# A change to a kernel

A Trainium2 kernel in raw Bass. Each change is traced through the code before it is run; then its result is given, and at the end why.

## The inputs

From the reference program:

~~~python
D_MODEL = 1024
BATCH = 1
SEQ = 256
DEPTH = 2
DEC_BATCH = 8
DEC_SEQ = 4
PAST_LEN = 1024
PAGE_SIZE = 128
HG_HEADS = 4
HG_DIM = 128
HG_WIDTH = HG_HEADS * HG_DIM
SSM_HEADS = 8
SSM_HEAD_DIM = 64
SSM_WIDTH = SSM_HEADS * SSM_HEAD_DIM
SSM_GROUPS = 2
SSM_STATE = 128
SSM_CONV = 4
SSM_CONV_DIM = SSM_WIDTH + 2 * SSM_GROUPS * SSM_STATE
ATT_WINDOWS = (128, 512, 2048)
ATT_DILATIONS = (1, 4, 16)
ATT_N_GROUPS = 3
ATT_HEADS = 4
ATT_HEAD_DIM = 64
ATT_WIDTH = ATT_HEADS * ATT_HEAD_DIM
ATT_KEYS = 128
ATT_BLOCK = 128
ATT_SCALE = ATT_HEAD_DIM ** -0.5
SCAN_CHUNK = 64
OFF_HG = 0
OFF_SSM = OFF_HG + 4 * HG_WIDTH
OFF_ATT = OFF_SSM + SSM_WIDTH + SSM_CONV_DIM + SSM_HEADS
OFF_GATE = OFF_ATT + ATT_N_GROUPS * 3 * ATT_WIDTH
N_IN = OFF_GATE + 3 * D_MODEL
D_FF = 11 * D_MODEL // 4
N_EXPERTS = 8
TOP_K = 2
D_FF_EXPERT = 7 * D_MODEL // 2
N_DENSE = (DEPTH + 1) // 2
N_MOE = DEPTH // 2
EPS = 1e-6
kernel_name = 'hybrid_hgrn2_ssd_dilated_decoder_step'
~~~

The reference program's inputs, by name, type and shape:

~~~text
x_prompt: float32 [1, 256, 1024]
x_sample: float32 [8, 4, 1024]
state_hgrn: float32 [2, 8, 4, 128, 128]
state_ssm: float32 [2, 8, 8, 64, 128]
state_conv: float32 [2, 8, 3, 1024]
cache_kv_w128: float32 [2, 8, 128, 2, 4, 64]
cache_kv_w512: float32 [2, 8, 512, 2, 4, 64]
cache_kv_w2048: float32 [2, 8, 1024, 2, 4, 64]
w_in: float32 [2, 1024, 8968]
mix_norm: float32 [2, 1024]
hgrn_lb_logits: float32 [2, 512]
hgrn_norm: float32 [2, 128]
ssm_conv_w: float32 [2, 4, 1024]
ssm_conv_b: float32 [2, 1024]
ssm_dt_bias: float32 [2, 8]
ssm_a_log: float32 [2, 8]
ssm_d: float32 [2, 8]
ssm_norm: float32 [2, 512]
att_q_norm: float32 [2, 3, 64]
att_k_norm: float32 [2, 3, 64]
w_out_hgrn: float32 [2, 512, 1024]
w_out_ssm: float32 [2, 512, 1024]
w_out_att: float32 [2, 256, 1024]
w_o: float32 [2, 1024, 1024]
ffn_norm: float32 [2, 1024]
w_ffn_up: float32 [1, 1024, 5632]
w_ffn_down: float32 [1, 2816, 1024]
w_router: float32 [1, 1024, 8]
w_moe_up: float32 [1, 8, 1024, 7168]
w_moe_down: float32 [1, 8, 3584, 1024]
~~~

## The kernel

This version passes the check below. Parts that the changes do not touch are left out, as marked.

~~~python
from contextlib import ExitStack
import concourse.bass as bass
from concourse import mybir
F32 = mybir.dt.float32
I32 = mybir.dt.int32
U32 = mybir.dt.uint32
ALU = mybir.AluOpType
ACT = mybir.ActivationFunctionType
AX = mybir.AxisListType
P = 128
D = 1024
KT = D // P
# ... lines 13 to 15 left out
DEPTH = 2
HH, SH, AH = 4, 8, 4
AG = 3
# ... lines 19 to 31 left out
N_IN = OFF_ATT + AG * 3 * 256 + 3 * D
BLK = [(0, 128), (128, 128), (256, 32)]
# ... lines 34 to 53 left out
NKEY = 128 + 4 * 128 + 4 * 64 + AG * TS
# ... lines 55 to 72 left out
def hybrid_decoder(nc, x_prompt, x_sample, state_hgrn, state_ssm, state_conv, cache_kv_w128, cache_kv_w512,
# ... lines 74 to 79 left out
    with ctx:
        def sb(name, shape, dt=F32):
            return ctx.enter_context(nc.sbuf_tensor(name, shape, dt))
        def sem(name):
            return ctx.enter_context(nc.semaphore(name))
# ... lines 85 to 89 left out
        xT = sb("xT", [P, KT, T])
# ... lines 91 to 94 left out
        def view(base, at, *shape):
            n = 1
            for s in shape:
                n *= s
            v = base[:, at:at + n]
            if len(shape) == 2:
                v = v.rearrange("p (a b) -> p a b", a=shape[0])
            elif len(shape) == 3:
                v = v.rearrange("p (a b c) -> p a b c", a=shape[0], b=shape[1])
# ... lines 104 to 156 left out
        kvtok = view(arena, 0, 3, AG, 512)
# ... lines 158 to 161 left out
        qxz = view(arena, 14592, AG, 4, P)
        kv_rows = view(small, 0, NKEY)
        qxs = view(small, NKEY, AG, 4, 32)
# ... lines 165 to 167 left out
        pTn = view(arena, 9216 + 9 * P, AG, P)
        om = [view(over, 2304 + 512 * i, 2, 256) for i in range(2)]
        assert 14592 + AG * 4 * P == 16128 and NKEY + AG * P <= 1400
# ... lines 171 to 177 left out
        xrow = [xT[:, :, :].rearrange("p k t -> p (k t)")[:, D * b:D * b + D] for b in range(2)]
# ... lines 179 to 204 left out
        rcount = arena[0:1, 10308:10312]
        wr = view(arena, 10768, KT, NEXP)
        rounds = arena[0:1, 10312:10313].bitcast(I32)
        rstd = arena[:, 10836:10836 + T]
        assert 10836 + T <= MOE0
        sc = [view(arena, 16128, 1, 384), view(arena, 16512, 2, 384)]
        PT = [view(arena, 17280, 1, 384), view(arena, 17664, 2, 384)]
        ident = sb("ident", [P, P])
        ones = sb("ones", [P, P])
        pairs = sb("pairs", [P, P])
        lmask = sb("lmask", [P, 7, P])
        causal = sb("causal", [P, P])
        scausal = sb("scausal", [TS, DB, DS])
        seqm = sb("seqm", [TS, DB])
        halfm = sb("halfm", [P, DB // 2])
        fourth = sb("fourth", [P, SH])
        own_row = sb("own_row", [P, 2, 4 * DS])
        amask = sb("amask", [P, 2, 3 * P])
        smask = sb("smask", [P, P])
        rmask = sb("rmask", [P, DS])
        nmask = sb("nmask", [P, AG * TS])
        hmask = sb("hmask", [P, 2 * AH])
        tmask = sb("tmask", [P, 2 * DS])
        reset = sb("reset", [P, T])
        iota = sb("iota", [P, P])
        steps = sb("steps", [P, 5 * T])
        dts = steps[0:SH, :].rearrange("p (i t) -> p i t", i=5)
        hg = [view(arena, 2688, TT, KT, 32), view(steps, 0, TT, KT, 32)]
        last_cols = [view(arena, 10368, T), view(arena, 10368 + T, T), view(steps, KT * CAP, T)]
        kb_far = [v[:, 5:7, :] for v in whole] + [view(steps, 0, 2, 256), view(over, 1280, 2, 256)]
        vecs = sb("vecs", [P, DEPTH, V_N])
        lb = sb("lb", [P, DEPTH, 2, 4])
        hv = sb("hv", [SH, DEPTH, 3])
        wdt = sb("wdt", [P, KT, SH])
        dskip = sb("dskip", [P, DEPTH, 4])
        ep = sb("ep", [P, 4, TS])
        col = sb("col", [P, 40])
        eps = sb("eps", [P, 1])
        lbe = sb("lbe", [P, DEPTH, 4])
        bank = [ctx.enter_context(nc.psum_tensor(f"bank{i}", [P, 512], F32)) for i in range(8)]
        signals = {name: sem(name) for name in PER | FFN_PER}
        raised = dict.fromkeys(PER | FFN_PER, 0)
        def at(name, L, k=1):
            return signals[name], L * PER[name] + k
        def at_norm(name, L, which, k=1):
            if which == 0:
                return at(name, L, k)
            return signals[FFN_NAME[name]], k
        def norm_signal(name, which):
            return FFN_NAME[name] if which else name
        FFN_NAME = dict(x_gained="f_gained", x_squared="f_squared", x_summed="f_summed", rstd_ready="f_rstd", h_ready="f_ready")
        def up(name):
            raised[name] += 1
            return signals[name], 1
        bank_filled = [sem(f"bank_filled{i}") for i in range(8)]
# ... lines 260 to 266 stand in the diff
        conv_out, kv_out = [0] * DEPTH, [0] * DEPTH
        up_exp, a_ready, lb_exp = map(
            sem, ("up_exp", "a_ready", "lb_exp"))
        stores = [0]
        k_in = [sem(f"k_in{i}") for i in range(8)]
        k_used, om_used = sem("k_used"), sem("om_used")
        act_order, dve_order, pool_order = sem("act_order"), sem("dve_order"), sem("pool_order")
        jobs, fills = {}, [0] * 8
        def job(key, b):
            assert key not in jobs, key
            jobs[key] = (b, fills[b])
            fills[b] += 1
        acc_n = [0]
        def acc_job(key):
            job(key, 5 + acc_n[0] % 3)
            acc_n[0] += 1
        def level_banks(i):
            return (0, 1, 2) if i % 2 == 0 else (3, 4, 2)
        def level_end(L, i):
            return ("lvl", L, i, 0 if i == 7 else 2 if LEVELS[i] < DS else 1)
        def out_beside_scores(n):
            return [(0, n)] + [(1, n // 2)] * (n % 2)
        def plan_mixer(L):
            job(("norm", L, 0), 0)
            for t in range(N_PROJ):
                acc_job(("proj", L, t))
                if t == AT_VTOK:
                    for b in range(3):
                        job(("vtok", L, b), 1 + b)
                    job(("cstate", L), 4)
                if t == AT_DT:
                    acc_job(("dt", L))
                if t == AT_DT + 2:
                    acc_job(("dt_sum", L))
                i = (t - AT_LEVEL) // 2
                if t % 2 == AT_LEVEL % 2 and 0 <= i < 8:
                    b = level_banks(i)
                    job(("lvl", L, i, 0), b[0])
                    if i < 7:
                        job(("lvl", L, i, 1), b[1])
                    if LEVELS[i] < DS:
                        job(("lvl", L, i, 2), b[2])
                if t == AT_SAME:
                    for k in range(3):
                        job(("lvl", L, "same", k), (3, 4, 2)[k])
                if t == AT_KD:
                    for b in range(3):
                        job(("kdtok", L, b), b)
                if t == AT_CTAIL:
                    job(("ctail", L, 0), 4)
                    job(("ctail", L, 1), 0)
                if t == AT_HG_ST:
                    job(("hg_st", L), 3)
                if t in AT_HEAD:
                    h = AT_HEAD.index(t)
# ... lines 322 to 364 left out
            for g in range(AG):
# ... lines 366 to 393 left out
            for m in range(KT):
                acc_job(("wo", L, m))
                if L == DEPTH - 1 and m % 4 == 0:
                    for b in range(3):
                        job(("htok", b, m // 4), b)
                if L == DEPTH - 1 and m == 0:
# ... lines 400 to 408 left out
        for b in range(3):
            job(("xin", b, 0), 2 * b % 4)
            job(("xin", b, 1), 2 * b % 4 + 1)
        for L in range(DEPTH):
            job(("vecs", L), 4)
        for L in range(DEPTH):
            job(("dskip", L), 4)
        for L in range(DEPTH):
# ... lines 417 to 423 left out
        def filled(key):
            b, n = jobs[key]
            return bank_filled[b], n + 1
        def drained(key):
            b, n = jobs[key]
            return bank_drained[b], n + 1
        def psum(key):
            return bank[jobs[key][0]]
# ... lines 432 to 455 left out
        def plan_slabs(L):
# ... lines 457 to 460 left out
            for br, w in enumerate((w_out_hgrn, w_out_ssm)):
# ... lines 462 to 473 left out
        for L in range(DEPTH):
# ... lines 475 to 489 left out
        loop_signals = {name: sem(name) for name in LOOP}
        loop_raised = dict.fromkeys(LOOP, 0)
        (w_router_in, rounds_ready, dve_loop, top_apart, top_exp, chosen_ready, router_x, router_sq, token_rstd) = map(
            sem, ("w_router_in", "rounds_ready", "dve_loop", "top_apart", "top_exp", "chosen_ready", "router_x",
                  "router_sq", "token_rstd"))
        (x_seeded, tok_half0, tok_half1, slots_ready, x_scattered, x_here, y_out, y_added, out_stored,
         wait_passed) = map(
            sem, ("x_seeded", "tok_half0", "tok_half1", "slots_ready", "x_scattered", "x_here", "y_out", "y_added",
                  "out_stored", "wait_passed"))
        router_summed = sem("router_summed")
        tok_scaled, picked, gathered, first_here, row_turned, last_picked, last_turned, last_copied, last_rows = map(
            sem, ("tok_scaled", "picked", "gathered", "first_here", "row_turned", "last_picked", "last_turned",
                  "last_copied", "last_rows"))
        rows_back = sem("rows_back")
# ... lines 504 to 522 left out
        slab_here = [sem(f"slab_here{i}") for i in range(MRING)]
        done_after = {}
        for i, part in enumerate(eslabs):
# ... lines 526 to 535 left out
        def _(sp):
            issued = [0]
            def weights_until(n_end):
                for n in range(issued[0], n_end):
                    if n >= RING:
                        sp.wait_ge(*filled(last_use[n - RING]))
                    for c0, src in slabs[n]:
                        k, w = src.shape[1], src.shape[2]
# ... lines 544 to 563 left out
            for b, (t0, n) in enumerate(BLK):
                src = x_prompt[0, t0:t0 + n, :] if t0 < TP else x_sample.rearrange("b i d -> (b i) d")
                sp.dma_start(arena[0:n, b * D:(b + 1) * D], src).then_inc(x_in, 16)
            for L in range(DEPTH):
# ... lines 568 to 628 left out
                sp.wait_ge(*filled(("kvtok", L, AG - 1, 2)))
# ... lines 630 to 643 left out
                for g, dst in enumerate((p_kv128, p_kv512, p_kv2048)):
# ... lines 645 to 649 left out
                for g, dst in enumerate((s_kv128, s_kv512, s_kv2048)):
# ... lines 651 to 657 left out
            sp.wait_ge(*filled(("oT", DEPTH - 1)))
# ... lines 659 to 663 left out
            with sp.Fori(0, end) as r:
                for e in range(NEXP):
                    it = expert(r, e)
                    for n, (kind, k0, nk) in enumerate(eslabs):
# ... lines 668 to 680 left out
                for b, (t0, n) in enumerate(BLK):
# ... lines 682 to 685 left out
            sp.wait_ge(st_out, 16 * 2 * DEPTH)
            for i in range(2):
                sp.wait_ge(s0_in[i], 16 * 4 * DEPTH)
                sp.wait_ge(h0_in[i], 16 * 4 * DEPTH)
        @block.gpsimd
        def _(pool):
# ... lines 692 to 701 left out
            gp.affine_select(out=ident[:, :], in_=ident[:, :], compare_op=ALU.not_equal, fill=1.0, base=0,
                             pattern=[[-1, P]], channel_multiplier=1).then_inc(ident_ready, 1)
            pool.wait_ge(ident_ready, 1)
# ... lines 705 to 710 left out
            for i, h in enumerate(LEVELS[:7]):
# ... lines 712 to 750 left out
            gp.iota(cI, pattern=[[1, TS]], base=0, channel_multiplier=0).then_inc(consts_ready, 1)
            for L in range(DEPTH):
# ... lines 753 to 813 left out
            with pool.Fori(0, end) as r:
# ... lines 815 to 817 left out
                for b, (t0, n) in enumerate(BLK):
# ... lines 819 to 825 left out
                for b, (t0, n) in enumerate(BLK):
# ... lines 827 to 829 left out
        def _(pe):
# ... lines 831 to 844 left out
            def turn(out, in_):
                k, m = in_.shape
# ... lines 847 to 879 left out
            def proj_slab(L, keys, nk, src):
                w = take_slab(nk, P * len(keys))
                for i, key in enumerate(keys):
# ... lines 883 to 888 left out
            def token_rows(key, src, blk, tiles, fourfold=True):
                t0, n = BLK[blk]
                acc = open_bank(key)
                for i, m in enumerate(tiles):
# ... lines 893 to 1020 left out
            def dt_rows(L):
                acc = open_bank(("tokc", L))
                pe.wait_ge(*at("dt_ready", L))
                for b, (t0, n) in enumerate(BLK):
                    for i, r in enumerate((2, 0, 4)):
# ... lines 1026 to 1057 left out
            def ssd_y(L, j):
# ... lines 1059 to 1064 left out
                for i, (c0, c1, n, b, w0) in enumerate(parts):
# ... lines 1066 to 1178 left out
            def kv_rows_of(L):
                pe.wait_ge(*at("qk_ready", L, AG))
                for g in range(AG):
                    for b in range(3):
                        run(token_rows(("kvtok", L, g, b), att, b, [*heads_of(g, 2, 2), *heads_of(g, 4, 2)], False))
            def scores(L, n, k):
# ... lines 1185 to 1187 left out
                for g in range(AG):
# ... lines 1189 to 1191 left out
            def turn_weights(L, n, k):
# ... lines 1193 to 1195 left out
                for g in range(AG):
                    ins = turn(acc[:, P * g:P * g + P], sc[n % 2][:, k, P * g:P * g + P])
                close_bank(ins, ("pt", L, n, k))
            def weigh(L, n):
# ... lines 1200 to 1203 left out
                for k in range(tb + 1):
# ... lines 1205 to 1208 left out
                    for g in range(AG):
# ... lines 1210 to 1228 left out
            def sample_scores(L, pair):
# ... lines 1230 to 1251 left out
                if pair == 3:
                    for g in range(AG):
# ... lines 1254 to 1259 left out
            def sample_weights(L):
# ... lines 1261 to 1270 left out
                for g in range(AG):
# ... lines 1272 to 1278 left out
            def sample_new_values(L):
                oT = open_bank(("oT", L))
                pe.wait_ge(*drained(("pS", L, 1)))
                for p in range(2):
                    for g in range(AG):
# ... lines 1284 to 1324 left out
            def skip_columns():
                for L in range(DEPTH):
                    acc = open_bank(("dskip", L))
                    for j in range(4):
                        for e in range(2):
                            ins = put(acc[64 * e:64 * e + 64, j:j + 1], row_to(2 * j + e, 64), hv[:, L, 2:3])
                    close_bank(ins, ("dskip", L))
            def mixer(L):
                for t in range(N_PROJ):
                    run(proj_tile(L, t))
                    if t == 0:
                        pe.wait_ge(consts_ready, 1)
# ... lines 1337 to 1389 left out
                if L == DEPTH - 1:
# ... lines 1391 to 1393 left out
                for s in range(NS_WO):
                    w = take_slab(KT, 256)
                    for i in range(2):
# ... lines 1397 to 1403 left out
                        if L == DEPTH - 1 and s == 0 and i == 0:
                            pe.sem_inc(loop_signals["m_slab"], 2)
                        m = 2 * s + i
                        if L == DEPTH - 1 and m > 0:
                            router_tile(m - 1)
                    n_slab[0] += 1
                if L == DEPTH - 1:
                    router_tile(KT - 1)
            def router_tile(m):
                if m == 0:
                    pe.wait_ge(w_router_in, 16)
                    open_bank(("logits", 0))
                acc = psum(("logits", 0))
                pe.wait_ge(router_x, m + 1)
                for b, (t0, n) in enumerate(BLK):
                    ins = put(acc[0:n, 8 * b:8 * b + 8], hT[:, m, t0:t0 + n], wr[:, m, :], m == 0 and b == 0,
                              m == KT - 1 and b == 2)
                if m == KT - 1:
                    close_bank(ins, ("logits", 0))
                for b, (t0, n) in enumerate(BLK):
                    key = ("htok", b, m // 4)
                    rows = open_bank(key) if m % 4 == 0 else psum(key)
                    ins = turn(rows[0:n, P * (m % 4):P * (m % 4) + P], hT[:, m, t0:t0 + n])
                    if m % 4 == 3:
                        close_bank(ins, key)
            def dense(L):
                for s in range(NS_DUP):
                    w = take_slab(2 * KT, P)
                    for t in range(2):
                        key = ("up", L, s, t)
                        acc = open_bank(key)
                        src = xg if s == 0 else hT
                        for k in range(KT):
                            if s == 0 and t == 0:
                                pe.wait_ge(*at_norm("x_gained", L, 1, k + 1))
                            if s == 1 and t == 0:
                                pe.wait_ge(*at_norm("h_ready", L, 1, k + 1))
                            ins = put(acc[:, 0:T], w[:, KT * t + k, :], src[:, k, :], k == 0, k == KT - 1)
                        close_bank(ins, key)
                        if s == 0 and t == 0:
                            mean_over_features(L, 1)
                    n_slab[0] += 1
                h = NDT // 2
                for m in range(KT):
                    acc = open_bank(("down", L, m))
                    for half in range(2):
                        w = take_slab(h, P)
                        for k in range(h):
                            if m == 0:
                                pe.wait_ge(*drained(("up", L, half * h + k, 1)))
                            ins = put(acc[:, 0:T], w[:, k, :], ff[:, half * h + k, :],
                                      half == 0 and k == 0, half == 1 and k == h - 1)
                        n_slab[0] += 1
                    close_bank(ins, ("down", L, m))
            pe.wait_ge(ident_ready, 1)
            pe.wait_ge(x_in, 48)
            for b, (t0, n) in enumerate(BLK):
                for k in range(2):
                    acc = open_bank(("xin", b, k))
                    for i in range(4):
# ... lines 1464 to 1471 stand in the diff
            for L in range(DEPTH):
                mixer(L)
                if L == 0:
                    dense(L)
            def turn_rows(b):
                t0, n = BLK[b]
                for k in range(2):
                    acc = open_bank(("xrow", b, k))
                    for i in range(4):
                        ins = turn(acc[0:n, P * i:P * i + P], xT[:, 4 * k + i, t0:t0 + n])
                    close_bank(ins, ("xrow", b, k))
            sums = open_bank(("sums", 0))
            pe.wait_ge(router_summed, KT - 1)
            for b, (t0, n) in enumerate(BLK):
                ins = put(sums[0:n, b:b + 1], xsq[:, 0, t0:t0 + n], ones[:, 0:1], b == 0, b == 2)
            close_bank(ins, ("sums", 0))
            pe.wait_ge(*drained(("wo", 1, KT - 1)))
            pe.sem_inc(loop_signals["m_slab"], LOOP["m_slab"] - 18)
            turn_rows(0)
            turn_rows(1)
            acc = open_bank(("rank", 0))
            pe.wait_ge(chosen_ready, 1)
            for b, (t0, n) in enumerate(BLK):
                for c in range(b + 1):
                    rows = P if c < b else n
                    to = ones[0:P, 0:n] if c < b else causal[0:n, 0:n]
                    put(acc[0:n, 8 * b:8 * b + 8], to, chosen[0:rows, c, :], b == 0, False)
            for b, (t0, n) in enumerate(BLK):
                ins = put(acc[0:1, 32:32 + NEXP], ones[0:n, 0:1], chosen[0:n, b, :], False, b == 2)
            close_bank(ins, ("rank", 0))
            turn_rows(2)
            pe.wait_ge(*drained(("htok", 2, 1)))
            pe.wait_ge(*drained(("rank", 0)))
            gate_bank, up_bank, y_bank = (0, 1, 2), (3, 4, 5), (6, 7)
            first_bank = (2, 4)
            end = pe.alloc_register("pe_rounds")
            with pe.Fori(0, end) as r:
                pe.wait_ge(tok_half0, 3)
                pe.wait_ge(tok_half1, 3)
                pe.wait_ge(picked, 3 * r + 3)
                for k in range(KT):
                    for b, (t0, n) in enumerate(BLK):
                        for q in range(4):
                            ins = put(bank[first_bank[k // 4]][32 * q:32 * q + 32, CAP * (k % 4):CAP * (k % 4) + CAP],
                                      htokv[0:n, b, q, 32 * k:32 * k + 32], first_pick[0:n, b, :], b == 0, b == 2)
                    if k % 4 == 3:
                        ins.then_inc(gathered, 1)
                for b in range(3):
                    for k in range(2):
                        pe.wait_ge(*drained(("xrow", b, k)))
                for e in range(NEXP):
                    it = expert(r, e)
                    def turn_last(b):
                        for tb, (t0, nt) in enumerate(BLK):
# ... lines 1526 to 1586 left out
                for tb, (t0, nt) in enumerate(BLK):
# ... lines 1588 to 1599 left out
        def _(act):
# ... lines 1601 to 1611 left out
            def empty(ins, key):
                ins.then_inc(bank_drained[jobs[key][0]], 1)
                act.wait_ge(*drained(key))
            def fn(out, in_, f, **kw):
                return nc.scalar.activation(out, in_, f, **kw)
            def copy_out(out, key, src):
                act.wait_ge(*filled(key))
                empty(fn(out, src, ACT.Copy), key)
            def halve_out(out, key, src):
                act.wait_ge(*filled(key))
                empty(fn(out, src, ACT.Copy, scale=0.5), key)
            def features_mean(L, which):
                for m in range(KT):
# ... lines 1625 to 1628 left out
                    say_norm(fn(hT[:, m, :], xT[:, m, :], ACT.Square), "x_squared", L, which, m + 1)
                act.wait_ge(consts_ready, 1)
# ... lines 1631 to 1669 left out
            def conv_tails(L):
                for k in range(2):
                    key = ("ctail", L, k)
                    act.wait_ge(*filled(key))
                    step(fn(crows[0:3, 512 * k:512 * k + 512], psum(key)[0:3, :], ACT.Copy))
                    empty(fn(crows[32:56, 512 * k:512 * k + 512], psum(key)[32:56, :], ACT.Copy), key)
# ... lines 1676 to 1683 left out
            def dt_rows(L):
                key = ("tokc", L)
                act.wait_ge(*filled(key))
                empty(fn(tokc.rearrange("p a b c -> p (a b c)"), psum(key)[:, 0:72], ACT.Copy), key)
# ... lines 1688 to 1719 left out
            def attention(L):
                act.wait_ge(*at("ssm_done", L))
                for g in range(AG):
                    for b, (t0, n) in enumerate(BLK):
# ... lines 1724 to 1758 left out
                step(fn(pT0, psum(key)[:, 0:P], ACT.Copy))
                empty(fn(pTn[0:TS].rearrange("p a r -> p (a r)"), psum(key)[0:TS, P:512], ACT.Copy), key)
                key = ("pS", L, 2)
                copy_out(pT2.rearrange("p a r -> p (a r)"), key, psum(key)[:, 0:2 * P])
            def first_factors():
                for L in range(DEPTH):
                    key = ("dskip", L)
                    copy_out(dskip[:, L, :], key, psum(key)[:, 0:4])
                for L in range(DEPTH):
                    ins = fn(hv[:, L, 1:2], hv[:, L, 1:2], ACT.Exp)
# ... lines 1769 to 1774 left out
            def mixer(L):
# ... lines 1776 to 1780 left out
                for t in range(N_PROJ):
# ... lines 1782 to 1798 left out
                    elif t < 28:
                        act.wait_ge(*filled(key))
                        step(fn(xpad[:, t - 20, TAIL:PADW], psum(key)[:, 0:TP], ACT.Copy))
                        v = xpad[:, t - 20, PADW:PADT].rearrange("p (b c) -> p b c", b=DB)[:, :, TAIL:TAIL + DS]
                        empty(fn(v, tail4(psum(key)[:, TP:T]), ACT.Copy), key)
# ... lines 1804 to 1835 left out
                        decayed_keys(L)
                        dt_log(L)
                    if t == AT_CTAIL:
                        conv_tails(L)
                    if t == AT_HG_ST:
                        hgrn_prompt_state(L)
                        dt_exp(L)
                        act.wait_ge(*at("conv_done", L))
                        say(fn(cve[:, :, 0:CW], cv[:, :, 0:CW], ACT.Tanh), "conv_exp", L)
                    if t == AT_TOKC:
                        dt_rows(L)
                    if t == AT_HG_MEAN - 1:
                        hgrn_squares(L)
                    if t == AT_HG_MEAN:
                        hgrn_rstd(L)
                    if t in AT_QK:
                        qk_rstd(L, AT_QK.index(t))
                    if t + 1 in AT_QK:
                        qk_squares(L, AT_QK.index(t + 1))
                    if t == AT_BTOK:
                        ssd_b_rows(L)
                    if t == AT_SSM_ST:
                        copy_out(ssm_st, ("ssm_st", L), psum(("ssm_st", L))[:, :])
                    if t in AT_STATE:
                        j = AT_STATE.index(t)
                        for k in range(2):
                            hkey = ("h0T", L, j, k)
                            copy_out(h0T[j % 2][:, 4 * k:4 * k + 4, :].rearrange("n b p -> n (b p)"), hkey,
                                     psum(hkey)[:, :])
                    if t == AT_SSM_MEAN - 1:
                        ssd_squares(L)
                    if t == AT_SSM_MEAN:
                        ssd_rstd(L)
                attention(L)
            def dense(L):
                features_mean(L, 1)
                for s in range(NS_DUP):
                    key = ("up", L, s, 0)
                    e = ffe[s % 4]
                    if s >= 3:
                        act.wait_ge(*drained(("up", L, max(s - 4, 0), 1)))
                    if s == 0:
                        act.wait_ge(*drained(("up", L, 0, 0)))
                        fn(ffe[3], e, ACT.Tanh, scale=0.5).then_inc(up_exp, 1)
                        continue
                    act.wait_ge(*filled(key))
                    fn(e, psum(key)[:, 0:T], ACT.Tanh, scale=0.5).then_inc(up_exp, 1)
            for L in range(DEPTH):
                vr = arena[:, 3 * D + P * L:3 * D + P * L + P]
                rows = [(V_MIX, mix_norm[L].rearrange("(a p) -> a p", p=P)),
                        (V_FFN, ffn_norm[L].rearrange("(a p) -> a p", p=P)),
                        (V_CW, ssm_conv_w[L].rearrange("j (a p) -> (j a) p", p=P)),
                        (V_CB, ssm_conv_b[L].rearrange("(a p) -> a p", p=P)),
                        (V_SN, ssm_norm[L].rearrange("(a p) -> a p", p=P)),
# ... lines 1890 to 1913 stand in the diff
                    dense(L)
            def token_copies(half):
                for b, (t0, n) in enumerate(BLK):
                    key = ("htok", b, half)
                    act.wait_ge(*filled(key))
                    out = htokv[0:n, b, :, P * half:P * half + P].rearrange("t g (k f) -> t k g f", k=4)
                    src = psum(key)[0:n, :].rearrange("t (k g f) -> t k g f", k=4, g=4)
                    ins = fn(out, src, ACT.Copy)
                    ins.then_inc((tok_half0, tok_half1)[half], 1)
                    act.wait_ge((tok_half0, tok_half1)[half], b + 1)
                    act.sem_inc(bank_drained[jobs[key][0]], 1)
            for m in range(KT):
                act.wait_ge(*drained(("wo", 1, m)))
                ins = fn(xsq[:, m, :], xT[:, m, :], ACT.Square)
                ins.then_inc(router_sq, 1)
                act.wait_ge(router_sq, m + 1)
                if m == 5:
                    token_copies(0)
            step(fn(t_ln[:, 0:1], eps[:, :], ACT.Ln))
            key = ("sums", 0)
            act.wait_ge(*filled(key))
            step(fn(t_ln[:, 0:2], psum(key)[:, 0:2], ACT.Ln, scale=1.0 / D, bias=eps[:, :]))
            empty(fn(t_ln[0:TS, 2:3], psum(key)[0:TS, 2:3], ACT.Ln, scale=1.0 / D, bias=eps[0:TS, :]), key)
            ins = fn(t_rstd, t_ln, ACT.Exp, scale=-0.5)
            ins.then_inc(token_rstd, 1)
            token_copies(1)
            act.wait_ge(token_rstd, 1)
            act.wait_ge(top_apart, 1)
            ins = fn(rw[:, 0, :], rw[:, 0, :], ACT.Exp)
            ins.then_inc(top_exp, 1)
            act.wait_ge(top_exp, 1)
            act.wait_ge(*filled(("xrow", 2, 1)))
            for b, (t0, n) in enumerate(BLK):
                for k in range(2):
                    key = ("xrow", b, k)
                    copy_out(xrow[b][0:n, 512 * k:512 * k + 512], key, psum(key)[0:n, :])
            advance(act, "m_exp", "m_y")
            end = act.alloc_register("act_rounds")
            def load_rows(e):
                for q, src in enumerate(slots_of(xslots, e)):
                    act.dma_start(hraw[32 * q:32 * q + 32, :].rearrange("p (b c) -> p b c", b=TT), src).then_inc(x_here, 16)
            def store_rows(e):
                for q, dst in enumerate(slots_of(yslots, e)):
                    act.dma_start(dst, yb[32 * q:32 * q + 32, :, :]).then_inc(y_out, 16)
            with act.Fori(0, end) as r:
                for i in range(2):
                    act.wait_ge(gathered, 2 * r + i + 1)
                    fn(hg[0][:, :, 4 * i:4 * i + 4, :].rearrange("p f k t -> p k f t"),
                       bank[(2, 4)[i]][:, 0:4 * CAP].rearrange("p (k f t) -> p k f t", k=4, f=TT), ACT.Copy
                       ).then_inc(first_here, 1)
                for b, (t0, n) in enumerate(BLK):
                    fn(htok[0:n, b, :], htok[0:n, b, :], ACT.Copy, scale=pick_scale[0:n, b:b + 1]).then_inc(tok_scaled, 1)
                act.wait_ge(tok_scaled, 3 * r + 3)
                act.sem_inc(wait_passed, 1)
                act.wait_ge(x_scattered, 96 * (r + 1))
                load_rows(1)
                for e in range(NEXP):
# ... lines 1971 to 1981 left out
                    if e == NEXP - 1:
                        for b in range(TT):
                            act.wait_ge(last_turned, 3 * r + b + 1)
                            fn(last_cols[b], bank[6 + b % 2][:, 0:T], ACT.Copy).then_inc(last_copied, 1)
# ... lines 1986 to 1990 left out
                    fn(yf[:, 0:512], bank[6][:, :], ACT.Copy).then_inc(*lup("m_y"))
                    fn(yf[:, 512:768], bank[7][:, 0:256], ACT.Copy).then_inc(*lup("m_y"))
# ... lines 1993 to 1997 left out
        def _(dve):
# ... lines 1999 to 2007 left out
            def empty(ins, key):
                ins.then_inc(bank_drained[jobs[key][0]], 1)
                dve.wait_ge(*drained(key))
# ... lines 2011 to 2018 left out
            def gain(L, which, m):
                v = (V_FFN if which else V_MIX) + m
                ins = ve.tensor_scalar(xg[:, m, :], xT[:, m, :], vecs[:, L, v:v + 1], None, ALU.mult)
# ... lines 2022 to 2031 left out
            def normalise(L, which):
                dve.wait_ge(*at_norm("rstd_ready", L, which))
                v = V_MIX if which == 0 else V_FFN
                for m in range(KT):
                    ins = ve.scalar_tensor_tensor(hT[:, m, :], xT[:, m, :], vecs[:, L, v + m:v + m + 1], rstd,
# ... lines 2037 to 2077 left out
            def level_mask(L, i):
# ... lines 2079 to 2084 left out
                for b, a in enumerate((a00, a11, aS)):
# ... lines 2086 to 2175 left out
            def dt_start(L):
                dve.wait_ge(*drained(("dt_sum", L)))
                step(ve.tensor_scalar(u, yall[0:SH, 9, :], hv[:, L, 0:1], None, ALU.add))
                say(ve.scalar_tensor_tensor(dt_tmp, u, -1.0, u, ALU.mult, ALU.min), "dt_neg", L)
            def dt_sums(L):
# ... lines 2181 to 2183 left out
                step(ve.tensor_scalar(cum, u, hv[:, L, 1:2], -1.0, ALU.mult, ALU.mult))
# ... lines 2185 to 2259 left out
            def sample_queries(L):
                step(ve.memset(qxs, 0.0))
                step(ve.memset(qxz, 0.0))
                for p in range(2):
                    for e in range(2):
                        r = slice(64 * e, 64 * e + 64)
                        for g in range(AG):
# ... lines 2267 to 2300 left out
            def sample_rows(L):
# ... lines 2302 to 2315 left out
                empty(masked(896, near, 384, AG * TS, nmask[:, :], False), near)
# ... lines 2317 to 2340 left out
            def mixer(L):
# ... lines 2342 to 2406 left out
                if L == DEPTH - 1:
# ... lines 2408 to 2412 left out
                for m in range(KT):
                    key = ("wo", L, m)
                    dve.wait_ge(*filled(key))
                    empty(halved(xT[:, m, :], psum(key)[:, 0:T], xT[:, m, :], ALU.add), key)
# ... lines 2417 to 2422 left out
                    if L == DEPTH - 1:
                        g = V_FFN + m
                        ins = ve.tensor_scalar(hT[:, m, :], xT[:, m, :], vecs[:, L, g:g + 1], None, ALU.mult)
# ... lines 2426 to 2431 left out
            def dense(L):
# ... lines 2433 to 2453 left out
                for m in range(KT):
                    key = ("down", L, m)
                    dve.wait_ge(*filled(key))
                    empty(tt(xT[:, m, :], xT[:, m, :], psum(key)[:, 0:T], ALU.add), key)
# ... lines 2458 to 2461 left out
            def lower_bounds():
                dve.wait_ge(lb_exp, 1)
                step(tt(s4, lbe[:, 0, :], lbe[:, 1, :], ALU.add))
                step(ve.reciprocal(s4, s4))
                for L in range(DEPTH):
                    step(tt(lbe[:, L, :], lbe[:, L, :], s4, ALU.mult))
                step(tt(s4, lbe[:, 0, :], lbe[:, 1, :], ALU.add))
                step(tt(lb[:, 0, 0, :], lbe[:, 0, :], lbe[:, 0, :], ALU.subtract))
                step(tt(lb[:, 1, 0, :], s4, lbe[:, 0, :], ALU.subtract))
                step(ve.tensor_scalar(lb[:, :, 1, :], lb[:, :, 0, :], -1.0, 1.0, ALU.mult, ALU.add))
            def attention_masks():
                dve.wait_ge(consts_ready, 1)
                dI = yall[:, 0:2, 0:P].bitcast(I32)
                tI = yall[:, 4:6, 0:P].bitcast(I32)
                tF = yall[:, 6:8, 0:P]
                nearF = yall[:, 2, 4:4 + P]
                for g, dil in enumerate((1, 4, 16)):
                    out = amask[:, :, P * g:P * g + P]
                    step(ve.tensor_scalar(tI, dI, dil - 1, None, ALU.bitwise_and))
                    step(ve.tensor_copy(tF, tI))
                    step(ve.tensor_scalar(tF, tF, 0.0, None, ALU.is_equal))
                    step(ve.tensor_copy(out, dI))
                    if g == 0:
                        step(ve.tensor_scalar(nearF, out[:, 1, :], 128.0, None, ALU.is_le))
                    step(ve.tensor_scalar(out, out, 0.0, None, ALU.is_ge))
                    step(tt(out, out, tF, ALU.mult))
                    if g == 0:
                        step(tt(out[:, 1, :], out[:, 1, :], nearF, ALU.mult))
                    step(ve.tensor_scalar(out, out, 1.0, -NEG, ALU.subtract, ALU.mult))
                pI, cI = yall[:, 2, 0:2].bitcast(I32), yall[:, 3, 0:TS].bitcast(I32)
                qI = yall[:, 3, 32:64].bitcast(I32)
                rI = yall[:, 2, 140:146].bitcast(I32)
                rF = yall[:, 2, 146:152]
                tok_p, seq_p, pair_p, head_p, half_p = (rF[:, i:i + 1] for i in range(5))
                tok_c, seq_c = yall[:, 3, 64:96], yall[:, 3, 96:128]
                step(ve.tensor_scalar(rI[:, 0:1], pI[:, 0:1], 3, None, ALU.bitwise_and))
                step(ve.tensor_scalar(rI[:, 1:2], pI[:, 0:1], 6, None, ALU.logical_shift_right))
                for i, shift, low in ((2, 3, 3), (3, 2, 7), (4, 4, 1)):
                    step(ve.tensor_scalar(rI[:, i:i + 1], pI[:, 0:1], shift, None, ALU.logical_shift_right))
                    step(ve.tensor_scalar(rI[:, i:i + 1], rI[:, i:i + 1], low, None, ALU.bitwise_and))
                step(ve.tensor_copy(rF[:, 0:5], rI[:, 0:5]))
                step(ve.scalar_tensor_tensor(seq_p, pair_p, 2.0, seq_p, ALU.mult, ALU.add))
                step(ve.tensor_scalar(qI, cI, 3, None, ALU.bitwise_and))
                step(ve.tensor_copy(tok_c, qI))
                step(ve.tensor_scalar(cI, cI, 2, None, ALU.logical_shift_right))
                step(ve.tensor_copy(seq_c, cI))
                step(ve.tensor_scalar(smask[:, :], iota[:, :], tok_p, None, ALU.is_ge))
                step(ve.tensor_scalar(rmask[:, :], iota[:, 0:DS], tok_p, None, ALU.is_equal))
                step(ve.tensor_scalar(hmask[:, :], iota[:, 0:2 * AH], head_p, None, ALU.is_equal))
                step(ve.scalar_tensor_tensor(half_p, half_p, float(DS), tok_p, ALU.mult, ALU.add))
                step(ve.tensor_scalar(tmask[:, :], iota[:, 0:2 * DS], half_p, None, ALU.is_equal))
                step(ve.tensor_scalar(seq_c, seq_c, seq_p, None, ALU.is_equal))
                for g in range(AG):
                    o = nmask[:, TS * g:TS * g + TS]
                    step(ve.tensor_scalar(o, tok_c, tok_p, None, ALU.is_le if g == 0 else ALU.is_equal))
# ... lines 2517 to 2525 stand in the diff
                add_square(0, 0, m)
            dve.wait_ge(*drained(("vecs", 1)))
            l0, l1 = (vecs[:, L, V_LB:V_LB + 4] for L in range(DEPTH))
            m4, s4 = col[:, 0:4], col[:, 4:8]
            step(tt(m4, l0, l1, ALU.max))
            step(tt(lbe[:, 0, :], l0, m4, ALU.subtract))
            ins = tt(lbe[:, 1, :], l1, m4, ALU.subtract)
            ins.then_inc(lb_ready, 1)
            dve.wait_ge(lb_ready, 1)
            for L in range(DEPTH):
                mixer(L)
                if L == 0:
                    dense(L)
            dve.wait_ge(stored, 16 * kv_out[1])
            key = ("logits", 0)
            dve.wait_ge(*filled(key))
            step(ve.tensor_copy(lg[:, 0:2, :].rearrange("p b e -> p (b e)"), psum(key)[:, 0:16]))
            empty(ve.tensor_copy(lg[0:TS, 2, :], psum(key)[0:TS, 16:24]), key)
            for b, (t0, n) in enumerate(BLK):
                step(ve.max(top[0:n, b, :], lg[0:n, b, :]))
                step(ve.max_index(topi[0:n, b, :], top[0:n, b, :], lg[0:n, b, :]))
            step(ve.tensor_copy(topf.rearrange("p b e -> p (b e)"), topi.rearrange("p b e -> p (b e)")))
            step(tt(pick, iota[:, 0:NEXP].unsqueeze(1).unsqueeze(1).to_broadcast([P, 3, 2, NEXP]),
                    topf[:, :, 0:2].unsqueeze(3).to_broadcast([P, 3, 2, NEXP]), ALU.is_equal))
            ins = tt(chosen, pick[:, :, 0, :], pick[:, :, 1, :], ALU.add)
            ins.then_inc(chosen_ready, 1)
            dve.wait_ge(chosen_ready, 1)
            step(tt(order2[:, :, 0], topf[:, :, 0], topf[:, :, 1], ALU.min))
            step(tt(order2[:, :, 1], topf[:, :, 0], topf[:, :, 1], ALU.max))
            step(tt(pick, iota[:, 0:NEXP].unsqueeze(1).unsqueeze(1).to_broadcast([P, 3, 2, NEXP]),
                    order2.unsqueeze(3).to_broadcast([P, 3, 2, NEXP]), ALU.is_equal))
            step(ve.tensor_scalar(first_slot, order2, float(CAP), OFF_END - 1, ALU.mult, ALU.add))
            step(ve.tensor_scalar(lo_0, order2[:, :, 0], 0.0, None, ALU.is_equal))
            step(ve.tensor_scalar(hi_7, order2[:, :, 1], float(NEXP - 1), OFF_END, ALU.is_equal, ALU.mult))
            e1, den, p1, p2 = (rw[:, i, :] for i in range(4))
            step(tt(e1, top[:, :, 1], top[:, :, 0], ALU.subtract))
            dve.wait_ge(token_rstd, 1)
            ins = tt(e1, e1, t_rstd, ALU.mult)
            ins.then_inc(top_apart, 1)
            dve.wait_ge(top_apart, 1)
            step(ve.tensor_copy(pick_scale, t_rstd))
            def to_slots(step, done):
                step(ve.tensor_scalar(near, rank2, 1.0, None, ALU.is_ge))
                step(ve.scalar_tensor_tensor(near, rank2, float(CAP), near, ALU.is_le, ALU.mult))
                step(tt(place, rank2, first_slot, ALU.add))
                step(ve.scalar_tensor_tensor(slot_row, near, -OFF_END, place, ALU.mult, ALU.add))
                step(tt(hi_at, place[:, :, 1], hi_7, ALU.add))
                step(ve.scalar_tensor_tensor(rank_7, rank2[:, :, 1], 1.0 / OFF_END, hi_7, ALU.mult, ALU.mult))
                ins = ve.scalar_tensor_tensor(slot_early, near[:, :, 1], -OFF_END, hi_at, ALU.mult, ALU.add)
                ins.then_inc(slots_ready, 1)
                dve.wait_ge(slots_ready, done)
            def pick_first(step):
                step(tt(rank_0, rank2[:, :, 0], lo_0, ALU.mult))
                for b, (t0, n) in enumerate(BLK):
# ... lines 2580 to 2612 left out
            def add_expert(b, rows, weight):
                n = BLK[b][1]
                ve.scalar_tensor_tensor(xrow[b][0:n, :], rows[b][0:n, :], weight, xrow[b][0:n, :],
                                        ALU.mult, ALU.add).then_inc(y_added, 1)
            with dve.Fori(0, end) as r:
# ... lines 2618 to 2627 left out
                for e in range(NEXP):
# ... lines 2629 to 2649 left out
                    else:
                        for b, (t0, n) in enumerate(BLK):
# ... lines 2652 to 2661 left out
                for b in range(3):
                    add_expert(b, ylo, masked[0:BLK[b][1], b, 0:1])
                for b in range(3):
                    dve.wait_ge(y_added, 18 * r + b + 1)
                    add_expert(b, yhi, early2[0:BLK[b][1], b:b + 1])
                dve.wait_ge(y_added, 18 * r + 6)
                for b, (t0, n) in enumerate(BLK):
# ... lines 2669 to 2680 left out
        assert raised == {k: DEPTH * v for k, v in PER.items()} | FFN_PER, raised
# ... lines 2682 to 2690 left out
def kernel(**inputs):
# ... lines 2692 to 2697 left out
    for name in _INS:
        a = _np.ascontiguousarray(inputs[name])
        arrays[f"in_{name}_dram"] = a
        args.append(nc.dram_tensor(f"in_{name}_dram", a.shape, _mybir.dt.from_np(a.dtype), kind="ExternalInput").ap())
    for i, shape in enumerate(_OUTS):
        args.append(nc.dram_tensor(f"out_{i}_dram", shape, _mybir.dt.float32, kind="ExternalOutput").ap())
# ... lines 2704 to 2706 left out
~~~

## The check

Each version is built for the chip and then run in the instruction-level simulator with its race detector on. The run must end, and the outputs must be finite and agree with the reference within bounds. A version can fail by a data race, a semaphore race, a deadlock, NaN or inf, wrong values, a read of memory that it has not written, or a refusal by the build. The simulator fills memory that was never written with NaN and refuses most reads of bytes that still belong to an earlier tile.

## Change 1, to the kernel above

~~~diff
--- before.py
+++ after.py
@@ -260,7 +260,8 @@
         bank_drained = [sem(f"bank_drained{i}") for i in range(8)]
         slab_in = [sem(f"slab_in{i}") for i in range(RING)]
         st_out = sem("st_out")
-        ident_ready, consts_ready, vecs_in, x_in = map(sem, ("ident_ready", "consts_ready", "vecs_in", "x_in"))
+        ident_ready, consts_ready, x_in = map(sem, ("ident_ready", "consts_ready", "x_in"))
+        vecs_in = [sem(f"vecs_in{L}") for L in range(DEPTH)]
         lb_ready, wdt_in, cstate_in, stored = map(sem, ("lb_ready", "wdt_in", "cstate_in", "stored"))
         s0_in = [sem(f"s0_in{i}") for i in range(2)]
         h0_in = [sem(f"h0_in{i}") for i in range(2)]
@@ -1464,8 +1465,8 @@
                         m = 4 * k + i
                         ins = turn(acc[:, P * i:P * i + n], arena[0:n, b * D + P * m:b * D + P * m + P])
                     close_bank(ins, ("xin", b, k))
-            pe.wait_ge(vecs_in, 16 * 14 * DEPTH)
             for L in range(DEPTH):
+                pe.wait_ge(vecs_in[L], 16 * 14)
                 acc = open_bank(("vecs", L))
                 ins = turn(acc[:, 0:V_N], arena[0:V_N, 3 * D + P * L:3 * D + P * L + P])
                 close_bank(ins, ("vecs", L))
@@ -1890,24 +1891,21 @@
                         (V_HN, hgrn_norm[L:L + 1, :]),
                         (V_LB, hgrn_lb_logits[L].rearrange("(a p) -> a p", p=P))]
                 for r, src in rows:
-                    act.dma_start(vr[r:r + src.shape[0], :], src).then_inc(vecs_in, 16)
+                    act.dma_start(vr[r:r + src.shape[0], :], src).then_inc(vecs_in[L], 16)
                 for r, src in ((V_QN, att_q_norm[L]), (V_KN, att_k_norm[L])):
                     for e in range(2):
-                        act.dma_start(vr[r:r + AG, 64 * e:64 * e + 64], src).then_inc(vecs_in, 16)
+                        act.dma_start(vr[r:r + AG, 64 * e:64 * e + 64], src).then_inc(vecs_in[L], 16)
                 for k, src in enumerate((ssm_dt_bias, ssm_a_log, ssm_d)):
-                    act.dma_start(hv[:, L, k:k + 1], src[L].rearrange("(h a) -> h a", a=1)).then_inc(vecs_in, 16)
-            for b, (t0, n) in enumerate(BLK):
-                for k in range(2):
-                    key = ("xin", b, k)
-                    act.wait_ge(*filled(key))
-                    empty(fn(xT[:, 4 * k:4 * k + 4, t0:t0 + n],
-                             psum(key)[:, :].rearrange("p (m t) -> p m t", m=4)[:, :, 0:n], ACT.Copy), key)
+                    act.dma_start(hv[:, L, k:k + 1], src[L].rearrange("(h a) -> h a", a=1)).then_inc(vecs_in[L], 16)
             for L in range(DEPTH):
                 key = ("vecs", L)
                 act.wait_ge(*filled(key))
                 step(fn(vecs[:, L, 0:V_CW], psum(key)[:, 0:V_CW], ACT.Copy))
                 step(fn(vecs[:, L, V_CW:V_SN], psum(key)[:, V_CW:V_SN], ACT.Copy, scale=0.5))
                 empty(fn(vecs[:, L, V_SN:V_N], psum(key)[:, V_SN:V_N], ACT.Copy), key)
+            for b in range(3):
+                for k in range(2):
+                    act.wait_ge(*drained(("xin", b, k)))
             for L in range(DEPTH):
                 mixer(L)
                 if L == 0:
@@ -2517,9 +2515,13 @@
                     step(tt(o, o, seq_c, ALU.mult))
                 for v in (smask, rmask, nmask):
                     step(ve.tensor_scalar(v[:, :], v[:, :], 1.0, -NEG, ALU.subtract, ALU.mult))
+            for b, (t0, n) in enumerate(BLK):
+                for k in range(2):
+                    key = ("xin", b, k)
+                    dve.wait_ge(*filled(key))
+                    empty(ve.tensor_copy(xT[:, 4 * k:4 * k + 4, t0:t0 + n],
+                                         psum(key)[:, :].rearrange("p (m t) -> p m t", m=4)[:, :, 0:n]), key)
             dve.wait_ge(*drained(("vecs", 0)))
-            for b in range(3):
-                dve.wait_ge(*drained(("xin", b, 1)))
             for m in range(KT):
                 gain(0, 0, m)
             for m in range(1, KT):
~~~

### Trace

1. Hunks in order.
 - Semaphores: the single `vecs_in` becomes a list of `DEPTH` = 2 semaphores, `vecs_in0` and `vecs_in1`.
 - PE: one wait for 16*14*2 = 448 becomes a wait for 224 on `vecs_in[L]` inside the loop. It touches arena columns 3D+128L and bank 4.
 - ACT DMAs: each increments its own layer's semaphore. The six xin copies (banks 0 to 3 into `xT`) leave ACT, and six waits on `drained(("xin", b, k))` come after the vecs copies.
 - DVE: six xin copies are added ahead of the wait for `drained(("vecs", 0))`, and the three waits on `drained(("xin", b, 1))` go.

2. Does each new semaphore reach 224? Per layer, `rows` has 7 entries, the V_QN/V_KN loop issues 2*2 = 4 DMAs, and the `hv` loop issues 3. That is 14 DMAs at 16 each, so 224 exactly. The wait asks for the full total, so no partial completion of any of the 14 can satisfy it. The Trainium skill's DMA page says only the full increment means the data has landed, and here that holds layer by layer. Layer 1's increments can no longer reach layer 0's count.

3. May something now touch layer 1's bytes while its DMAs are in flight? PE turns layer 0 while arena columns 3200 to 3327 and `hv[:, 1, :]` may still be landing. The layer 0 turn reads `3 * D + P * L` for L = 0, columns 3072 to 3199, which are disjoint. For L = 1, PE waits `vecs_in[1]` before the turn. Later `hv` users: `skip_columns` on PE follows that wait in PE's stream; `first_factors` on ACT follows `filled(("vecs", 1))`, a matmul PE issued after the wait; `dt_start` and `dt_sums` on DVE come in `mixer`, after `dve.wait_ge(*drained(("vecs", 1)))`. All four are covered.

4. DVE runs `gain(0, 0, m)` after only vecs 0 is drained. Could `xg` lie on the arena columns that layer 1's DMAs still write? The placement of `xg` is left out. Before the change, the vecs 1 turn could not begin until bank 4's vecs 0 was drained, both using bank 4 in sequence, so PE's read of columns 3200 to 3327 was already unordered with `gain`. An overlap would have raced in the passing version over the same columns. The new DMA overlap adds no column to that set.

5. Banks for xin: b = 0 gives 2*0%4 = 0 and 1; b = 1 gives 2 and 3; b = 2 gives 0 and 1 again. Wait values: (0,0) bank 0 count 1; (0,1) bank 1 count 1; (1,0) bank 2 count 1; (1,1) bank 3 count 1; (2,0) bank 0 count 2; (2,1) bank 1 count 2. DVE's loop takes them in PE's order. `empty` on DVE does `ins.then_inc(bank_drained[...], 1)` and `dve.wait_ge(*drained(key))`, so each copy is finished before the next begins.

6. Is there a cycle? PE fills banks 0 to 3 with no wait on a consumer, then for (2,0) needs bank 0 drained once, supplied by DVE's first copy. That copy needs only `filled(("xin", 0, 0))`. DVE's earlier text is the body of `attention_masks`, a function definition; the `for b` loop stands at the indentation of the DVE body, so the definition's `dve.wait_ge(consts_ready, 1)` does not stand in front of it. PE then does vecs 0, and vecs 1 after ACT drains vecs 0. ACT issues its DMAs first, waits filled vecs 0 and 1, then waits the xin drains, which DVE produces before it waits on vecs 0. DVE's wait for vecs 0 needs ACT's copies and, for them, PE, which from DVE needs only the xin drains already given. The chain is acyclic.

7. Operands of the new copy: `tensor_copy` fp32 from PSUM, one PSUM input, writing SBUF. Shape for b = 0: [128, 4, 128]. For b = 2: n = 32, source [128, 4, 32], target `xT[:, 4k:4k+4, 256:288]`. PE wrote `acc[:, P*i : P*i+n]` for i = 0 to 3 on all 128 partitions, since the turn of `arena[0:n, 128 columns]` yields 128 rows and n columns. Only written columns are read. VectorE may read PSUM, and GpSimd is not involved.

8. PSUM collisions: DVE reads bank 0 only after `filled`, and PE returns to bank 0 only after the drain. ACT reads bank 4 alone meanwhile. Bank 0 next holds `("norm", 0, 0)`, whose squares come from ACT after its six waits.

9. Readers of `xT`. DVE's `gain` follows six `empty` waits on DVE itself; this matters because the Trainium skill's VectorE page warns that the pipeline drain does not make a same-engine read-after-write safe. The semaphore waits provide it. ACT's `fn(hT[:, m, :], xT[:, m, :], ACT.Square)` in `features_mean` runs inside `mixer`, after the six new waits. The squares DVE adds come through ACT.

10. Removed waits: ACT lost `filled` on xin, but `drained` on all six implies it, so any ACT write over the x staging columns 0 to 3071 of the arena is still behind PE's reads. DVE lost `drained(("xin", b, 1))`, replaced by its own `empty` for k = 0 and 1.

11. A subtler loss: vecs drained used to imply xin drained, because ACT did both in order. Now it does not. Who could rely on that? PE opens banks by their own drain counts, DVE copies xT itself, and ACT waits explicitly. Pool's lines 753 to 813 are left out; no printed Pool line reads `xT` at the start.

12. Could ACT's wait on `bank_drained[0]` at 1 or 2 be met by a different increment? Increments 1 and 2 are both DVE's, serialised by the `empty` waits and by the refill. Increment 3 belongs to norm, which needs ACT past those waits. Banks 1 to 3 have their first increments only from DVE; a later fill of any of them must first see these. No ambiguity arises.

13. Semaphore total grows by one; the full list is not printed. Uses of `vecs_in` in left-out lines cannot be seen; all printed uses are indexed.

14. No fault followed through. The riskiest new access is ACT's Square of `xT`, now written by another engine; it is closed by `act.wait_ge(*drained(("xin", b, k)))`. The second is DVE's `gain`, closed by `empty`. The version is expected to pass.

Verdict before the run: it passes the check (chance of passing: 91 in 100).

### Result

The version passed the check. It also gave the right result on a Trainium2 chip.

## Why change 1 passed

A near version failed with a data race:

~~~text
RaceCondition: Single-core race (core 0)
READ(xT) without proper synchronization with prior op WRITE(xT) which is DVE instruction #3, but this READ is only synchronized with DVE instructions through #2.
Prior Instruction I-15535 : DVE TensorCopy wait:S[bank_filled2]>=1 out=[dt.float32@xT_set+128:[[2304, 128], [288, 4], [1, 128]]] in=[dt.float32@bank2_set:[[512, 128], [1, 512]]]  update:S[bank_drained2]++1
Current Instruction I-13557 : ACT Activation wait:S[bank_drained4]>=2 out=[dt.float32@hflat_set:[[2304, 128], [1, 288]]] in=[dt.float32@xT_set:[[2304, 128], [1, 288]], 0, 1, 0] func=ActivationFunctionType.Square  update:S[x_squared]++1
~~~

From that version to this one (the hunks that bear on the fault; 3 others are left out):

~~~diff
--- before.py
+++ after.py
@@ -1903,4 +1904,7 @@
                 step(fn(vecs[:, L, V_CW:V_SN], psum(key)[:, V_CW:V_SN], ACT.Copy, scale=0.5))
                 empty(fn(vecs[:, L, V_SN:V_N], psum(key)[:, V_SN:V_N], ACT.Copy), key)
+            for b in range(3):
+                for k in range(2):
+                    act.wait_ge(*drained(("xin", b, k)))
             for L in range(DEPTH):
                 mixer(L)
~~~

The easiest place to break was ACT's first read of `xT`. DVE now writes `xT`, while `features_mean` reads it on ACT with `fn(hT[:, m, :], xT[:, m, :], ACT.Square)`. The added loop `act.wait_ge(*drained(("xin", b, k)))` stands between ACT's vecs copies and `mixer(L)`. Each of the six copies increments its bank's drained semaphore when it completes, so all have finished before the Square.

The near version lacks that loop, and its message names this pair. The prior write, `wait:S[bank_filled2]>=1` into `xT_set+128`, is the copy of `("xin", 1, 0)`, the third DVE copy. The Square's last wait is `S[bank_drained4]>=2`, the one ACT makes after copying vecs 1.

Without the loop, ACT is ordered only behind DVE's first two copies. By the bank plan, PE had to see banks 0 and 1 drained once before filling them again for b = 2, then filled vecs, for which ACT waited. Nothing carried copy 3 to ACT, which agrees with "only synchronized with DVE instructions through #2".

The rule comes from the message and the code: a read on one engine needs a wait covering the other engine's write. In the kernel before change 1, ACT made these copies itself and `empty` waited for each.

The trace in hindsight. Step 9 decided it, with steps 6, 11 and 12: step 11 saw that vecs drained no longer implies xin drained, and step 9 named the Square behind "the six new waits". Recounted: 7 + 4 + 3 = 14 DMAs, 14 * 16 = 224, six xin drains over banks 0, 1, 2, 3, 0, 1.

Step 3 rests on left-out calls of `skip_columns`, `first_factors`, `dt_start` and `dt_sums`; step 4 on the unprinted place of `xg`, argued from the passing version; steps 11 and 13 on unseen Pool lines and `vecs_in` uses. The pass settles these doubts for the simulator run, and the right chip result shows no harm in that run.

To carry over. When a copy moves to another engine, list every reader that was ordered by the old engine's own waits, and check that each now waits for all of the moved writes, since bank reuse may carry only the first few.
